# A change to a kernel

A Trainium2 kernel in Tile for eight cores. Each change is traced through the code before it is run; then its result is given, and at the end why.

## The inputs

From the reference program:

~~~python
D_MODEL = 1024
BATCH = 1
SEQ = 1024
DEPTH = 2
ALPHA = (2 * DEPTH) ** 0.25
BETA = (8 * DEPTH) ** -0.25
N_EVEN = (DEPTH + 1) // 2
N_ODD = DEPTH // 2
CHUNK = 128
A_WIDTH = D_MODEL // 2
A_GROUPS = 4
A_GROUP_DIM = A_WIDTH // A_GROUPS
B_HEADS = 8
B_KV_HEADS = 2
B_HEAD_DIM = (D_MODEL // 2) // B_HEADS
CMP_STRIDE = 16
CMP_BLOCK = 2 * CMP_STRIDE
SEL_BLOCK = 64
N_SELECT = 16
WINDOW = 512
Q_BLOCK = 128
N_BUCKETS = 32
MAX_DISTANCE = 1024
CONV_WIDTH = 31
FFN_HIDDEN = ((8 * D_MODEL // 3 + 255) // 256) * 256
PROJ_WIDTH = 2 * A_WIDTH + B_HEADS * B_HEAD_DIM + 6 * B_KV_HEADS * B_HEAD_DIM + 3 * B_HEADS
NEG_INF = -1e30
FORCE = 1e9
kernel_name = "hybrid_gmlp_nsa_conformer_deepnorm"
~~~

The reference program's inputs, by name, type and shape, before any split over the cores:

~~~text
x: bfloat16 [1, 1024, 1024]
rel_bias: bfloat16 [32, 8]
hyb_w_in: bfloat16 [1, 1024, 2328]
hyb_w_out: bfloat16 [1, 1024, 1024]
gmlp_ln_g: bfloat16 [1, 512]
gmlp_ln_b: bfloat16 [1, 512]
gmlp_w_s: bfloat16 [1, 4, 128, 128]
gmlp_b_s: bfloat16 [1, 4, 128]
cmp_pe_k: bfloat16 [1, 32, 64]
cmp_w1_k: bfloat16 [1, 2048, 64]
cmp_w2_k: bfloat16 [1, 64, 64]
cmp_pe_v: bfloat16 [1, 32, 64]
cmp_w1_v: bfloat16 [1, 2048, 64]
cmp_w2_v: bfloat16 [1, 64, 64]
conv_w_in: bfloat16 [1, 1024, 2048]
conv_b_in: bfloat16 [1, 2048]
conv_dw_w: bfloat16 [1, 31, 1024]
conv_dw_b: bfloat16 [1, 1024]
conv_ln_g: bfloat16 [1, 1024]
conv_ln_b: bfloat16 [1, 1024]
conv_w_out: bfloat16 [1, 1024, 1024]
conv_b_out: bfloat16 [1, 1024]
ffn_w_gate: bfloat16 [2, 1024, 2816]
ffn_w_up: bfloat16 [2, 1024, 2816]
ffn_w_down: bfloat16 [2, 2816, 1024]
norm_mix_g: bfloat16 [2, 1024]
norm_mix_b: bfloat16 [2, 1024]
norm_ffn_g: bfloat16 [2, 1024]
norm_ffn_b: bfloat16 [2, 1024]
~~~

## The kernel

This version passes the check below. Lines that stand in the diff are not repeated here, as marked.

~~~python
import numpy as np
import ml_dtypes
import concourse.bass as bass
import concourse.tile as tile
from concourse import mybir
from concourse.masks import make_identity
AF = mybir.ActivationFunctionType
ALU = mybir.AluOpType
AX = mybir.AxisListType
BF = mybir.dt.bfloat16
F32 = mybir.dt.float32
P = 128
D = 1024
T = 1024
HID = 2816
ALPHA = 4 ** 0.25
EPS = 1e-5
MASK = -1e30
FLOOR = -1e29
BUCKET_START = [0, 1, 2, 3, 4, 5, 6, 7, 8, 9, 10, 11, 12, 13, 14, 15, 16, 21, 27, 35, 46, 59, 77, 99,
                128, 166, 216, 280, 363, 470, 609, 790]
WIN = 512
L_S = 1151
L_W = 767
L_C = 2016
OFF_G, OFF_W, OFF_C = 0, L_S, L_S + L_W
L_ALL = 8 * 512
def input_shard_spec():
    return {"rel_bias": (None, ("core_a", "core_b", "hbm"))}
def _one_hot():
    starts = np.array(BUCKET_START)
    oh = np.zeros((33, L_ALL), np.float32)
    def put(off, dists, limit=None):
        for n, d in enumerate(dists):
            if d < 0 or (limit is not None and d >= limit):
                oh[32, off + n] = 1.0
            else:
                oh[np.searchsorted(starts, d, side="right") - 1, off + n] = 1.0
    g = np.arange(L_S) - 127
    w = np.arange(L_W) - 127
    put(OFF_G, g)
    put(OFF_W, w, WIN)
    put(OFF_C, np.arange(L_C) - 1023)
    return oh.astype(ml_dtypes.bfloat16)
def kernel(tc, ins, outs):
    nc = tc.nc
    groups = [list(range(8))]
    pid = nc.partition_id()
    x = ins["x"][0]
    w_in = ins["hyb_w_in"][0]
    oh_dram = nc.inline_tensor(_one_hot(), name="bucket_onehot")
    gtab = nc.dram_tensor("gtab", [8, 512], BF)
    const = tc.alloc_tile_pool(name="const", bufs=1)
    ring = tc.alloc_tile_pool(name="ring", bufs=9)
# ... lines 55 to 64 stand in the diff
    ident_a = const.tile([P, P], BF, name="ident_a")
    nc.vector.tensor_scalar(ident_a[:], ident[:], ALPHA, None, ALU.mult)
    flip = const.tile([P, P], BF, name="flip")
    nc.gpsimd.memset(flip[:], 0.0)
    nc.gpsimd.affine_select(out=flip[:], in_=flip[:], pattern=[[1, P]], compare_op=ALU.not_equal, fill=1.0, base=-127,
# ... lines 70 to 75 stand in the diff
        n = var.shape[-1]
        tmp = work.tile([P, P], F32, name="rs_tmp")
# ... lines 78 to 129 stand in the diff
    w2 = att.tile([P, 64], BF, name="w2")
    nc.scalar.dma_start(w2[0:64, :], ins["cmp_w2_k"][0])
    nc.scalar.dma_start(w2[64:128, :], ins["cmp_w2_v"][0])
# ... lines 133 to 349 stand in the diff
            nc.vector.tensor_tensor(den[:], den[:], gate[:, i, :], ALU.mult)
            acc = work.tile([P, 64], F32, name="acc")
# ... lines 352 to 369 stand in the diff
    def residual(y, xTt, stop=True):
        for k in range(8):
            nc.tensor.matmul(y[:, k * P:(k + 1) * P], xTt[:, k, :], ident_a[:], start=False, stop=stop and k % 4 == 3)
    def ln_stats(y):
        st = work.tile([P, 2, 6], F32, name="st2")
        mv = work.tile([P, 2], F32, name="mv")
        rs = work.tile([P, 1], F32, name="rs")
        for h in range(2):
            nc.vector.bn_stats(st[:, h, :], y[:, h * 512:(h + 1) * 512])
# ... lines 379 to 401 stand in the diff
        def down(c, hT, wd, kts):
            for q in range(kts):
                for h in range(2):
                    nc.tensor.matmul(y[:, h * 512:(h + 1) * 512], hT[:, q, :], wd[:, q, h * 512:(h + 1) * 512],
                                     start=(c == 0 and q == 0), stop=False)
        pend = None
        for c, (lo, n) in enumerate(chunks):
            kts = n // P
            wg = wtile(cols("ffn_w_gate", layer, lo, n), 8, n)
            wu = wtile(cols("ffn_w_up", layer, lo, n), 8, n)
            wd = wtile(wd_src[:, c * 4:c * 4 + kts, :], kts, D)
            pg = psA.tile([P, 512], F32, name="psa", tag="a")
            pu = psA.tile([P, 512], F32, name="psa", tag="a")
# ... lines 415 to 421 stand in the diff
            if pend:
                down(*pend)
            pt = psT.tile([P, 8, P], BF, name="pst", tag="t")
            for q in range(kts):
                nc.tensor.transpose(pt[:, q, :], h[:, q * P:(q + 1) * P], ident[:])
            hT = lat.tile([P, 4, P], BF, name="hT", tag="hT", bufs=2)
            nc.vector.tensor_copy(hT[:, 0:kts, :], pt[:, 0:kts, :])
            pend = (c, hT, wd, kts)
        down(*pend)
        residual(y, xt)
    y = new_y()
    for k in range(8):
# ... lines 434 to 450 stand in the diff
    hg = cv.tile([P, D], BF, name="hg")
    w_ci = [wtile(cols("conv_w_in", 0, c * 512, 512), 8, 512) for c in (0, 2, 1, 3)]
    w_co = [wtile(cols("conv_w_out", 0, c * 512, 512), 8, 512) for c in range(2)]
    for c in range(2):
        pa = psA.tile([P, 512], F32, name="psa", tag="a")
        pg = psA.tile([P, 512], F32, name="psa", tag="a")
        for ps, w, off in ((pg, w_ci[2 * c + 1], 1024 + c * 512), (pa, w_ci[2 * c], c * 512)):
# ... lines 458 to 464 stand in the diff
    for k in range(8):
        nc.tensor.transpose(pt[:, k, :], hg[:, k * P:(k + 1) * P], ident[:])
    hsend = cv.tile([P, 8, 30], BF, name="hsend")
    nc.vector.tensor_copy(hsend[:], pt[:, :, 98:128])
    nc.scalar.copy(hp[:, :, 32:160], pt[:])
    hflat = halo[:].rearrange("p r k t -> p r (k t)")[:, 1:9, :]
    with tc.collective(replica_groups=groups, shared_outs=[hflat], sems=1) as cc:
        (recv,) = cc.sems
        inc = cc.remote_dma_broadcast_einops(hflat, hsend[:].rearrange("p k t -> p (k t)"), remote_sem=recv,
                                             repeat="R p f -> S p R f")
        cc.wait_inc(recv, inc, acquire=[hflat])
    nc.vector.tensor_copy(hp[:, :, 2:32], halo[:, bass.ds(pid, 1), :, :].rearrange("p o k t -> p (o k) t"))
    cps = psY.tile([P, 8, P], F32, name="cps", tag="y")
    cT = cv.tile([P, 8, P], BF, name="cT")
    sq = cv.tile([P, 8, P], BF, name="sq")
    for ct in range(8):
        for tp in range(31):
            nc.tensor.matmul(cps[:, ct, :], diag[ct][:, tp, :], hp[:, ct, 2 + tp:130 + tp], start=(tp == 0), stop=(tp == 30))
        b = prmT[:, rows["conv_dw_b"] + ct:rows["conv_dw_b"] + ct + 1]
# ... lines 484 to 507 stand in the diff
            nc.scalar.activation(sT[:, ct, :], zc[:, ct, :], AF.Silu, bias=b, scale=g)
    y = new_y()
    for h in range(2):
        hs = slice(h * 512, h * 512 + 512)
        nc.tensor.matmul(y[:, hs], ones[0:1, :], brow[:, 2 * D + h * 512:2 * D + h * 512 + 512], start=True, stop=False)
    residual(y, x2, stop=False)
# ... lines 514 to 533 stand in the diff
        cc.wait_inc(recv, inc, acquire=[every[:]])
    nc.sync.dma_start(outs[0][0].rearrange("(r p) f -> p r f", p=P), every[:])
    for pl in (fin, lat, psY, psT, psA, work, ring, const):
        pl.release()
~~~

## The check

Each version is built for the chip and then run in the instruction-level simulator with its race detector on. The run must end, and the outputs must be finite and agree with the reference within bounds. A version can fail by a data race, a semaphore race, a deadlock, NaN or inf, wrong values, a read of memory that it has not written, or a refusal by the build. The simulator fills memory that was never written with NaN and refuses most reads of bytes that still belong to an earlier tile. Tile gives a tile its slot at its first write; tiles of one tag take their slots in the order in which the code first writes them, while other ready work may be reordered; a deadlock over slots is found when the kernel is built.

## Change 1, to the kernel above

~~~diff
--- before.py
+++ after.py
@@ -55,10 +55,14 @@
     work = tc.alloc_tile_pool(name="work", bufs=2)
     psA = tc.alloc_tile_pool(name="psA", bufs=4, space=bass.MemoryType.PSUM)
     psT = tc.alloc_tile_pool(name="psT", bufs=2, space=bass.MemoryType.PSUM)
-    psY = tc.alloc_tile_pool(name="psY", bufs=1, space=bass.MemoryType.PSUM)
-    def wtile(src, kt, n, eng=None):
+    sync_dep = mybir.DependencyInfo(mybir.DependencyClass.Sync, mybir.DependencyReason.DATA)
+    w_dmas = []
+    def wtile(src, kt, n, depth=3):
         t = ring.tile([P, kt, n], BF, name="wt", tag="wt")
-        (eng or nc.sync).dma_start(t[:], src)
+        d = nc.sync.dma_start(t[:], src)
+        if len(w_dmas) >= depth:
+            tc.add_manual_dep(d.ins, w_dmas[-depth].ins.name, sync_dep, reason="bounded prefetch depth")
+        w_dmas.append(d)
         return t
     ident = const.tile([P, P], BF, name="ident")
     make_identity(nc, ident[:])
@@ -70,6 +74,10 @@
                             channel_multiplier=1)
     ones = const.tile([P, P], BF, name="ones")
     nc.vector.memset(ones[:], 1.0)
+    onesf = const.tile([P, P], F32, name="onesf")
+    nc.gpsimd.memset(onesf[:], 1.0)
+    identf = const.tile([P, P], F32, name="identf")
+    nc.vector.tensor_copy(identf[:], ident[:])
     mhalf = const.tile([P, P], F32, name="mhalf")
     nc.gpsimd.memset(mhalf[:], -0.5)
     def rsqrt_to(out, var):
@@ -78,52 +86,75 @@
         nc.vector.tensor_scalar(tmp[:, :n], var, EPS, None, ALU.add)
         nc.gpsimd.tensor_tensor(out, tmp[:, :n], mhalf[:, :n], ALU.pow)
     att = tc.alloc_tile_pool(name="att", bufs=1)
+    psS = tc.alloc_tile_pool(name="psS", bufs=2, space=bass.MemoryType.PSUM)
+    w_in_k = w_in.rearrange("(k p) n -> p k n", p=P)
+    xo = const.tile([P, D], BF, name="xo")
+    nc.sync.dma_start(xo[:], x[bass.ds(pid * P, P), :])
+    w_qkv = [wtile(w_in_k[:, :, lo:lo + n], 8, n) for lo, n in ((1024, 512), (1536, 512), (2048, 280))]
     early = tc.alloc_tile_pool(name="early", bufs=1)
     oh = early.tile([33, L_ALL], BF, name="oh")
     nc.scalar.dma_start(oh[:], oh_dram[:, :])
     tbl = att.tile([33, 1], BF, name="tbl")
     nc.vector.memset(tbl[32:33, :], MASK)
     nc.scalar.dma_start(tbl[0:32, :], ins["rel_bias"][:, :])
-    wq = early.tile([P, 8, 512], BF, name="wq")
-    nc.gpsimd.memset(wq[:, :, 64:128], 0.0)
-    w_in_k = w_in.rearrange("(k p) n -> p k n", p=P)
-    grp = pid // 4
-    nc.scalar.dma_start(wq[:, :, 0:64], w_in_k[:, :, bass.ds(1024 + pid * 64, 64)])
-    for dst, src in enumerate((2, 3, 4, 5, 0, 1)):
-        nc.scalar.dma_start(
-            wq[:, :, 128 + 64 * dst:192 + 64 * dst], w_in_k[:, :, bass.ds(1536 + src * 128 + grp * 64, 64)])
-    nc.scalar.dma_start(wq[:, :, 64:67], w_in_k[:, :, bass.ds(2304 + pid * 3, 3)])
-    xn = [early.tile([P, D], BF, name=f"xn{i}") for i in range(8)]
-    for i in range(8):
-        nc.sync.dma_start(xn[i][:], x[i * P:(i + 1) * P, :])
-    xo = const.tile([P, D], BF, name="xo")
-    nc.sync.dma_start(xo[:], x[bass.ds(pid * P, P), :])
-    prm = const.tile([96, P], BF, name="prm")
-    rows = {}
-    def row(name, ap, n):
-        r = rows.setdefault("_n", 0)
-        nc.scalar.dma_start(prm[r:r + n, :], ap)
-        rows[name] = r
-        rows["_n"] = r + n
-    for nm in ("norm_mix_g", "norm_mix_b", "norm_ffn_g", "norm_ffn_b"):
-        row(nm, ins[nm].rearrange("l (k p) -> (l k) p", p=P), 16)
-    for nm in ("conv_ln_g", "conv_ln_b", "conv_dw_b"):
-        row(nm, ins[nm].rearrange("l (k p) -> (l k) p", p=P), 8)
-    row("gmlp_b_s", ins["gmlp_b_s"][0], 4)
-    n_rows = rows["_n"]
-    dwr = [const.tile([124, P], BF, name=f"dwr{i}") for i in range(2)]
-    dw_rows = ins["conv_dw_w"][0].rearrange("t (k p) -> (t k) p", p=P)
-    for i in range(2):
-        nc.scalar.dma_start(dwr[i][:], dw_rows[i * 124:(i + 1) * 124, :])
-    brow = const.tile([1, 3 * D], BF, name="brow")
-    nc.scalar.dma_start(brow[:, 0:2 * D], ins["conv_b_in"][:, :])
-    nc.scalar.dma_start(brow[:, 2 * D:3 * D], ins["conv_b_out"][:, :])
-    gln = const.tile([P, 2, 512], BF, name="gln")
-    nc.scalar.dma_start(gln[:, 0, :], ins["gmlp_ln_g"][0:1, :].broadcast_to([P, 512]))
-    nc.scalar.dma_start(gln[:, 1, :], ins["gmlp_ln_b"][0:1, :].broadcast_to([P, 512]))
-    fln = const.tile([P, 2, D], BF, name="fln")
-    wsn = att.tile([P, 4, P], BF, name="wsn")
-    nc.scalar.dma_start(wsn[:], ins["gmlp_w_s"][0].rearrange("g t s -> t g s"))
+    def cols(name, layer, lo, n):
+        return ins[name][layer].rearrange("(k p) n -> p k n", p=P)[:, :, lo:lo + n]
+    w_uv = [None, None]
+    w_uv[1] = wtile(w_in_k[:, :, 512:1024], 8, 512)
+    def transpose_into(dst, src, n):
+        pt = psT.tile([P, 8, P], BF, name="pst", tag="t")
+        for k in range(n):
+            nc.tensor.transpose(pt[:, k, :], src[:, k * P:(k + 1) * P], ident[:])
+        nc.vector.tensor_copy(dst, pt[:, 0:n, :])
+    xoT = const.tile([P, 8, P], BF, name="xoT")
+    transpose_into(xoT[:], xo, 8)
+    K_S, K_W, K_C, V_C, Q_, V_S, V_W, G_, BLK = 0, 64, 128, 192, 256, 320, 385, 450, 456
+    send = att.tile([P, 8, BLK], BF, name="send")
+    rcv = att.tile([P, 8, BLK], BF, name="rcv")
+    nc.gpsimd.memset(send[:, :, V_S + 64:V_S + 65], 1.0)
+    nc.gpsimd.memset(send[:, :, V_W + 64:BLK], 1.0)
+    for c, n in ((0, 512), (1, 512), (2, 280)):
+        ps = psA.tile([P, 512], F32, name="psa", tag="a")
+        for k in range(8):
+            nc.tensor.matmul(ps[:, 0:n], xoT[:, k, :], w_qkv[c][:, k, :], start=(k == 0), stop=(k == 7))
+        if c == 0:
+            nc.vector.tensor_scalar(send[:, :, Q_:Q_ + 64], ps[:].rearrange("p (s d) -> p s d", s=8), 0.125, None, ALU.mult)
+        else:
+            for q, off in enumerate((K_C, V_C, K_S, V_S) if c == 1 else (K_W, V_W)):
+                dst = send[:, :, off:off + 64].rearrange("p (g s) d -> p g s d", g=2)
+                src = ps[:, q * P:(q + 1) * P].rearrange("p (g d) -> p g d", g=2).unsqueeze(2).broadcast_to([P, 2, 4, 64])
+                if q % 2:
+                    nc.vector.tensor_copy(dst, src)
+                else:
+                    nc.scalar.copy(dst, src)
+        if c == 2:
+            nc.vector.tensor_copy(send[:, :, G_:G_ + 3], ps[:, 256:280].rearrange("p (s d) -> p s d", s=8))
+    with tc.collective(replica_groups=groups, shared_outs=[rcv[:]], sems=1) as cc:
+        (recv,) = cc.sems
+        inc = cc.remote_dma_broadcast_einops(rcv[:], send[:], remote_sem=recv, rearrange="R p S f -> S p R f")
+        cc.wait_inc(recv, inc, acquire=[rcv[:]])
+    for b in range(2):
+        ps = psA.tile([P, 512], F32, name="psa", tag="a")
+        for r in range(4):
+            c = b * 4 + r
+            nc.tensor.matmul(ps[32 * r:32 * r + 1, :], tbl[:], oh[:, c * 512:(c + 1) * 512], start=True, stop=True,
+                             tile_position=(0, 32 * r))
+        gs = work.tile([P, 512], BF, name="gs")
+        for r in range(4):
+            nc.scalar.copy(gs[32 * r:32 * r + 1, :], ps[32 * r:32 * r + 1, :])
+            nc.gpsimd.dma_start(gtab[b * 4 + r:b * 4 + r + 1, :], gs[32 * r:32 * r + 1, :])
+    gflat = gtab[:, :].flatten()
+    def toeplitz(off, parts, step, n):
+        a = gflat[off:off + n].unsqueeze(0).broadcast_to([parts, n])
+        v = [list(p) for p in a.ap]
+        v[0] = [step, parts]
+        return bass.AP(tensor=a.tensor, offset=a.offset, ap=v)
+    tab_s = att.tile([P, T], BF, name="tab_s")
+    tab_w = att.tile([P, 640], BF, name="tab_w")
+    tab_c = att.tile([63, T], BF, name="tab_c")
+    nc.gpsimd.dma_start(tab_s[:], toeplitz(OFF_G, P, 1, T))
+    nc.gpsimd.dma_start(tab_w[:], toeplitz(OFF_W, P, 1, 640))
+    nc.gpsimd.dma_start(tab_c[:], toeplitz(OFF_C, 63, 16, T))
     w1 = att.tile([P, 32, 64], BF, name="w1")
     nc.scalar.dma_start(w1[0:64], ins["cmp_w1_k"][0].rearrange("(l d) o -> d l o", d=64))
     nc.scalar.dma_start(w1[64:128], ins["cmp_w1_v"][0].rearrange("(l d) o -> d l o", d=64))
@@ -133,217 +164,166 @@
     pe = att.tile([32, 2, 64], BF, name="pe")
     nc.scalar.dma_start(pe[:, 0, :], ins["cmp_pe_k"][0])
     nc.scalar.dma_start(pe[:, 1, :], ins["cmp_pe_v"][0])
-    def cols(name, layer, lo, n):
-        return ins[name][layer].rearrange("(k p) n -> p k n", p=P)[:, :, lo:lo + n]
-    w_uv = [wtile(w_in_k[:, :, c * 512:(c + 1) * 512], 8, 512) for c in range(2)]
+    w_uv[0] = wtile(w_in_k[:, :, 0:512], 8, 512)
+    gln = const.tile([P, 2, 512], BF, name="gln")
+    nc.scalar.dma_start(gln[:, 0, :], ins["gmlp_ln_g"][0:1, :].broadcast_to([P, 512]))
+    nc.scalar.dma_start(gln[:, 1, :], ins["gmlp_ln_b"][0:1, :].broadcast_to([P, 512]))
+    wsn = att.tile([P, 4, P], BF, name="wsn")
+    nc.scalar.dma_start(wsn[:], ins["gmlp_w_s"][0].rearrange("g t s -> t g s"))
+    prm = const.tile([32, P], BF, name="prm")
+    rows = {}
+    def row(name, ap, n):
+        r = rows.setdefault("_n", 0)
+        nc.scalar.dma_start(prm[r:r + n, :], ap)
+        rows[name] = r
+        rows["_n"] = r + n
+    row("gmlp_b_s", ins["gmlp_b_s"][0], 4)
+    for nm in ("conv_ln_g", "conv_ln_b", "conv_dw_b"):
+        row(nm, ins[nm].rearrange("l (k p) -> (l k) p", p=P), 8)
+    n_rows = rows["_n"]
+    dwr = [const.tile([124, P], BF, name=f"dwr{i}") for i in range(2)]
+    dw_rows = ins["conv_dw_w"][0].rearrange("t (k p) -> (t k) p", p=P)
+    for i in range(2):
+        nc.scalar.dma_start(dwr[i][:], dw_rows[i * 124:(i + 1) * 124, :])
     w_o = [wtile(cols("hyb_w_out", 0, c * 512, 512), 8, 512) for c in range(2)]
+    brow = const.tile([1, 3 * D], BF, name="brow")
+    nc.scalar.dma_start(brow[:, 0:2 * D], ins["conv_b_in"][:, :])
+    nc.scalar.dma_start(brow[:, 2 * D:3 * D], ins["conv_b_out"][:, :])
+    gb = {}
+    for layer in range(2):
+        for which in ("norm_mix", "norm_ffn"):
+            t = const.tile([P, 2, D], BF, name=f"{which}{layer}")
+            for j, sfx in enumerate(("_g", "_b")):
+                nc.scalar.dma_start(t[:, j, :], ins[which + sfx][layer:layer + 1, :].broadcast_to([P, D]))
+            gb[which, layer] = t
     chunks = [(c * 512, min(512, HID - c * 512)) for c in range(6)]
-    for b in range(2):
+    prmT = const.tile([P, 32], F32, name="prmT")
+    dwT = const.tile([P, 31, 8], F32, name="dwT")
+    wsT = att.tile([P, 4, P], BF, name="wsT")
+    uv = []
+    for c in (1, 0):
         ps = psA.tile([P, 512], F32, name="psa", tag="a")
-        for r in range(4):
-            c = b * 4 + r
-            nc.tensor.matmul(ps[32 * r:32 * r + 1, :], tbl[:], oh[:, c * 512:(c + 1) * 512], start=True, stop=True,
-                             tile_position=(0, 32 * r))
-        gs = work.tile([P, 512], BF, name="gs")
-        for r in range(4):
-            nc.vector.tensor_copy(gs[32 * r:32 * r + 1, :], ps[32 * r:32 * r + 1, :])
-            nc.scalar.dma_start(gtab[b * 4 + r:b * 4 + r + 1, :], gs[32 * r:32 * r + 1, :])
-    gflat = gtab[:, :].flatten()
-    def toeplitz(off, parts, step, n):
-        a = gflat[off:off + n].unsqueeze(0).broadcast_to([parts, n])
-        v = [list(p) for p in a.ap]
-        v[0] = [step, parts]
-        return bass.AP(tensor=a.tensor, offset=a.offset, ap=v)
-    tab_s = att.tile([P, T], BF, name="tab_s")
-    tab_w = att.tile([P, 640], BF, name="tab_w")
-    tab_c = att.tile([63, T], BF, name="tab_c")
-    nc.scalar.dma_start(tab_s[:], toeplitz(OFF_G, P, 1, T))
-    nc.scalar.dma_start(tab_w[:], toeplitz(OFF_W, P, 1, 640))
-    nc.scalar.dma_start(tab_c[:], toeplitz(OFF_C, 63, 16, T))
-    xT = att.tile([P, 8, T], BF, name="xT")
+        for k in range(8):
+            nc.tensor.matmul(ps[:], xoT[:, k, :], w_uv[c][:, k, :], start=(k == 0), stop=(k == 7))
+        t = att.tile([P, 512], F32, name=f"uv{c}")
+        nc.scalar.activation(t[:], ps[:], AF.Gelu_apprx_tanh)
+        uv.insert(0, t)
+    k_T = att.tile([P, T], BF, name="k_T")
+    kv_c = att.tile([P, T + 32], BF, name="kv_c")
+    q_s = att.tile([P, T], BF, name="q_s")
+    q_w = att.tile([P, T], BF, name="q_w")
+    nc.gpsimd.memset(q_s[64:128, :], 0.0)
+    nc.gpsimd.memset(q_w[0:64, :], 0.0)
+    pt = psT.tile([P, 8, P], BF, name="pst", tag="t")
     for i in range(8):
-        pt = psT.tile([P, 8, P], BF, name="pst", tag="t")
-        for k in range(8):
-            nc.tensor.transpose(pt[:, k, :], xn[i][:, k * P:(k + 1) * P], ident[:])
-        if i % 2:
-            nc.vector.tensor_copy(xT[:, :, i * P:(i + 1) * P], pt[:])
-        else:
-            nc.scalar.copy(xT[:, :, i * P:(i + 1) * P], pt[:])
-    xoT = const.tile([P, 8, P], BF, name="xoT")
-    pt = psT.tile([P, 8, P], BF, name="pst", tag="t")
-    for k in range(8):
-        nc.tensor.transpose(pt[:, k, :], xo[:, k * P:(k + 1) * P], ident[:])
-    nc.vector.tensor_copy(xoT[:], pt[:])
-    qT = att.tile([64, T], BF, name="qT")
-    gT = att.tile([P, T], BF, name="gT")
-    kv_s = att.tile([P, T], BF, name="kv_s")
-    kv_w = att.tile([P, T], BF, name="kv_w")
-    kv_c = att.tile([P, T + 32], BF, name="kv_c")
+        nc.tensor.transpose(pt[0:64, i, :], rcv[:, i, Q_:Q_ + 64], ident[:], tile_position=(0, 0))
+        nc.tensor.transpose(pt[64:128, i, :], rcv[:, i, Q_:Q_ + 64], ident[:], tile_position=(0, 64))
+    nc.vector.tensor_copy(q_s[0:64, :], pt[0:64].rearrange("p a b -> p (a b)"))
+    nc.scalar.copy(q_w[64:128, :], pt[64:128].rearrange("p a b -> p (a b)"))
+    pt = psT.tile([P, 8, P], BF, name="pst", tag="t")
+    for i in range(8):
+        nc.tensor.transpose(pt[:, i, :], rcv[:, i, K_S:K_S + P], ident[:])
+    nc.vector.tensor_copy(k_T[:, 0:512], pt[:, 0:4].rearrange("p a b -> p (a b)"))
+    nc.scalar.copy(k_T[:, 512:1024], pt[:, 4:8].rearrange("p a b -> p (a b)"))
+    pt = psT.tile([P, 8, P], BF, name="pst", tag="t")
+    for i in range(8):
+        nc.tensor.transpose(pt[:, i, :], rcv[:, i, K_C:K_C + P], ident[:])
+    nc.scalar.copy(kv_c[:, 0:T], pt[:].rearrange("p a b -> p (a b)"))
     pt = psT.tile([P, 8, P], BF, name="pst", tag="t")
     nc.tensor.transpose(pt[:, 0, 0:32], pe[:].rearrange("p a b -> p (a b)"), ident[0:32, 0:32])
     nc.vector.tensor_copy(kv_c[:, T:T + 32], pt[:, 0, 0:32])
-    for half in range(2):
-        hs = slice(half * 512, half * 512 + 512)
-        for ct, dst in ((3, kv_c), (0, None), (1, kv_s), (2, kv_w)):
-            ps = psA.tile([P, 512], F32, name="psa", tag="a")
-            for k in range(8):
-                nc.tensor.matmul(ps[:], wq[:, k, ct * P:(ct + 1) * P], xT[:, k, hs], start=(k == 0), stop=(k == 7))
-            if dst is None:
-                nc.vector.tensor_scalar(qT[:, hs], ps[0:64, :], 0.125, None, ALU.mult)
-                nc.scalar.activation(gT[64:128, hs], ps[64:128, :], AF.Tanh, scale=0.5)
-            elif ct == 1:
-                nc.vector.tensor_copy(dst[:, hs], ps[:])
-            else:
-                nc.scalar.copy(dst[:, hs], ps[:])
     gate = att.tile([P, 8, 3], F32, name="gate")
-    pt = psT.tile([P, 8, P], BF, name="pst", tag="t")
-    for i in range(8):
-        nc.tensor.transpose(pt[:, i, 0:64], gT[64:128, i * P:(i + 1) * P], ident[64:128, 64:128])
-    nc.vector.tensor_scalar(gate[:], pt[:, :, 0:3], 0.5, 0.5, ALU.mult, ALU.add)
-    vaug = {}
-    for nm, kv in (("s", kv_s), ("w", kv_w)):
-        va = att.tile([P, 8, 65], BF, name=f"v_{nm}")
-        nc.gpsimd.memset(va[:, :, 64:65], 1.0)
-        pt = psT.tile([P, 8, P], BF, name="pst", tag="t")
-        for i in range(8):
-            nc.tensor.transpose(pt[:, i, :], kv[:, i * P:(i + 1) * P], ident[:])
-        nc.vector.tensor_copy(va[:, :, 0:64], pt[:, :, 64:128])
-        vaug[nm] = va
+    nc.scalar.activation(gate[:], rcv[:, :, G_:G_ + 3], AF.Tanh, scale=0.5)
+    nc.vector.tensor_scalar(gate[:], gate[:], 0.5, 0.5, ALU.mult, ALU.add)
+    m_all = {nm: att.tile([P, 8], F32, name=f"m_{nm}") for nm in "csw"}
+    negm = {nm: att.tile([P, 8], BF, name=f"neg_{nm}") for nm in "csw"}
+    junk = att.tile([P, 512], BF, name="junk")
+    def backward(top, w):
+        a = k_T[:, top - w + 1:top + 1]
+        v = [list(p) for p in a.ap]
+        v[-1] = [-1, w]
+        return bass.AP(tensor=a.tensor, offset=a.offset + w - 1, ap=v)
+    def row_max(i):
+        ti = slice(i * P, (i + 1) * P)
+        for nm, qq, tab, n in (("s", q_s, tab_s, (i + 1) * P), ("w", q_w, tab_w, min(i + 1, 5) * P)):
+            m = m_all[nm]
+            for lo in range(0, n, 512):
+                w = min(512, n - lo)
+                ps = psS.tile([P, 512], F32, name="pss", tag="s")
+                nc.tensor.matmul(ps[:, 0:w], qq[:, ti], backward((i + 1) * P - 1 - lo, w), start=True, stop=True)
+                nc.vector.tensor_tensor_reduce(junk[:, 0:w], ps[:, 0:w], tab[:, lo:lo + w], 1.0,
+                                               m[:, i:i + 1] if lo else FLOOR, ALU.add, ALU.max, m[:, i:i + 1])
+    def negate(nm, sl):
+        nc.vector.tensor_scalar(negm[nm][:, sl], m_all[nm][:, sl], FLOOR, -1.0, ALU.max, ALU.mult)
+    def scores(kT, np_, qq, qlo, qhi, bias, nm):
+        ps = psA.tile([P, 512], F32, name="psa", tag="a")
+        n = qhi - qlo
+        nc.tensor.matmul(ps[0:np_, 0:n], kT, qq[:, qlo:qhi], start=True, stop=False)
+        nc.tensor.matmul(ps[0:np_, 0:n], flip[0:np_, 128 - np_:128], bias, start=False, stop=False)
+        for o in range(0, n, P):
+            i = (qlo + o) // P
+            nc.tensor.matmul(ps[0:np_, o:o + P], negm[nm][:, i:i + 1].broadcast_to([P, np_]), ident[:],
+                             start=False, stop=(o + P >= n))
+        return ps
+    for i in range(4):
+        row_max(i)
+    negate("s", slice(0, 4))
+    negate("w", slice(0, 4))
     ps = psA.tile([P, 512], F32, name="psa", tag="a")
-    for half in range(2):
-        pr = slice(64 * half, 64 * half + 64)
-        for l in range(32):
+    for l in range(32):
+        for half in range(2):
+            pr = slice(64 * half, 64 * half + 64)
             nc.tensor.matmul(ps[pr, 0:65], w1[pr, l, :], kv_c[pr, l:l + 1025:16], start=(l == 0), stop=(l == 31),
                              tile_position=(64 * half, 64 * half))
     cb = att.tile([P, 1], F32, name="cb")
     nc.vector.tensor_copy(cb[:], ps[:, 64:65])
     h1 = att.tile([P, 63], BF, name="h1")
     nc.scalar.activation(h1[:], ps[:, 0:63], AF.Gelu_apprx_tanh, bias=cb[:])
-    kcT = att.tile([64, 63], BF, name="kcT")
+    kcT = att.tile([P, 63], BF, name="kcT")
     v_c = att.tile([63, 65], BF, name="v_c")
+    nc.gpsimd.memset(kcT[64:128, :], 0.0)
     nc.gpsimd.memset(v_c[:, 64:65], 1.0)
     ps = psA.tile([P, 512], F32, name="psa", tag="a")
     nc.tensor.matmul(ps[0:64, 0:63], w2[0:64, :], h1[0:64, :], start=True, stop=True)
-    nc.vector.tensor_copy(kcT[:], ps[0:64, 0:63])
+    nc.vector.tensor_copy(kcT[0:64, :], ps[0:64, 0:63])
     ps = psA.tile([P, 512], F32, name="psa", tag="a")
     nc.tensor.matmul(ps[0:63, 0:64], h1[64:128, :], w2[64:128, :], start=True, stop=True)
     nc.vector.tensor_copy(v_c[:, 0:64], ps[0:63, 0:64])
-    prmT = const.tile([P, 96], F32, name="prmT")
-    dwT = const.tile([P, 31, 8], F32, name="dwT")
-    pt = psT.tile([P, 8, P], BF, name="pst", tag="t")
-    nc.tensor.transpose(pt[:, 0, 0:n_rows], prm[0:n_rows, :], ident[0:n_rows, 0:n_rows])
-    nc.vector.tensor_copy(prmT[:, 0:n_rows], pt[:, 0, 0:n_rows])
-    pt = psT.tile([P, 8, P], BF, name="pst", tag="t")
-    for i in range(2):
-        nc.tensor.transpose(pt[:, i, 0:124], dwr[i][:], ident[0:124, 0:124])
-        nc.vector.tensor_scalar(dwT[:].rearrange("p t k -> p (t k)")[:, i * 124:(i + 1) * 124], pt[:, i, 0:124], 0.5, None, ALU.mult)
-    wsT = att.tile([P, 4, P], BF, name="wsT")
-    pt = psT.tile([P, 8, P], BF, name="pst", tag="t")
-    for g in range(4):
-        nc.tensor.transpose(pt[:, g, :], wsn[:, g, :], ident[:])
-    nc.vector.tensor_copy(wsT[:], pt[:, 0:4, :])
-    nc.gpsimd.affine_select(out=wsT[:], in_=wsT[:], pattern=[[0, 4], [1, P]], compare_op=ALU.is_ge, fill=0.0, base=0,
-                            channel_multiplier=-1)
-    uv = []
-    for c in range(2):
-        ps = psA.tile([P, 512], F32, name="psa", tag="a")
-        for k in range(8):
-            nc.tensor.matmul(ps[:], xoT[:, k, :], w_uv[c][:, k, :], start=(k == 0), stop=(k == 7))
-        t = att.tile([P, 512], F32 if c else BF, name=f"uv{c}")
-        nc.scalar.activation(t[:], ps[:], AF.Gelu_apprx_tanh)
-        uv.append(t)
-    st = work.tile([P, 6], F32, name="st1")
-    mv = work.tile([P, 2], F32, name="mv")
-    rs = work.tile([P, 1], F32, name="rs")
-    nc.vector.bn_stats(st[:], uv[1][:])
-    nc.vector.bn_aggr(mv[:], st[:])
-    rsqrt_to(rs[:], mv[:, 1:2])
-    vz = att.tile([P, 512], BF, name="vz")
-    nc.vector.tensor_scalar(vz[:], uv[1][:], mv[:, 0:1], rs[:], ALU.subtract, ALU.mult)
-    nc.vector.tensor_tensor(vz[:], vz[:], gln[:, 0, :], ALU.mult)
-    nc.vector.tensor_tensor(vz[:], vz[:], gln[:, 1, :], ALU.add)
-    ps = psA.tile([P, 512], F32, name="psa", tag="a")
-    for g in range(4):
-        nc.tensor.matmul(ps[:, g * P:(g + 1) * P], wsT[:, g, :], vz[:, g * P:(g + 1) * P], start=True, stop=True)
-    cat = att.tile([P, D], BF, name="cat")
-    r0 = rows["gmlp_b_s"]
-    for g in range(4):
-        gs_ = slice(g * P, (g + 1) * P)
-        nc.vector.scalar_tensor_tensor(cat[:, gs_], ps[:, gs_], prmT[:, r0 + g:r0 + g + 1], uv[0][:, gs_], ALU.add, ALU.mult)
-    catT = const.tile([P, 8, P], BF, name="catT")
-    pt = psT.tile([P, 8, P], BF, name="pst", tag="t")
-    for k in range(4):
-        nc.tensor.transpose(pt[:, k, :], cat[:, k * P:(k + 1) * P], ident[:])
-    nc.scalar.copy(catT[:, 0:4, :], pt[:, 0:4, :])
-    m_s = att.tile([P, 8], F32, name="m_s")
-    m_w = att.tile([P, 8], F32, name="m_w")
-    m_c = att.tile([P, 8], F32, name="m_c")
-    junk = att.tile([P, T], BF, name="junk")
     ps = psA.tile([P, 8, 64], F32, name="psa", tag="a")
     for i in range(8):
         ti = slice(i * P, (i + 1) * P)
-        nc.tensor.matmul(ps[:, i, 0:63], qT[:, ti], kcT[:], start=True, stop=False)
+        nc.tensor.matmul(ps[:, i, 0:63], q_s[:, ti], kcT[:], start=True, stop=False)
         nc.tensor.matmul(ps[:, i, 0:63], tab_c[:, ti], flip[0:63, 65:128], start=False, stop=True)
-    nc.vector.tensor_reduce(m_c[:], ps[:, :, 0:63], AX.X, ALU.max)
-    def backward(kv, top, w):
-        a = kv[0:64, top - w + 1:top + 1]
-        v = [list(p) for p in a.ap]
-        v[-1] = [-1, w]
-        return bass.AP(tensor=a.tensor, offset=a.offset + w - 1, ap=v)
-    for i in range(8):
-        ti = slice(i * P, (i + 1) * P)
-        for kv, m, tab, k0 in ((kv_s, m_s, tab_s, 0), (kv_w, m_w, tab_w, max(0, (i - 4) * P))):
-            n = (i + 1) * P - k0
-            top = (i + 1) * P - 1
-            first = True
-            for lo in range(0, n, 512):
-                w = min(512, n - lo)
-                ps = psA.tile([P, 512], F32, name="psa", tag="a")
-                nc.tensor.matmul(ps[:, 0:w], qT[:, ti], backward(kv, top - lo, w), start=True, stop=True)
-                nc.vector.tensor_tensor_reduce(
-                    junk[:, 0:w], ps[:, 0:w], tab[:, lo:lo + w], 1.0,
-                    FLOOR if first else m[:, i:i + 1], ALU.add, ALU.max, m[:, i:i + 1])
-                first = False
-    negm = {}
-    for nm, m in (("c", m_c), ("s", m_s), ("w", m_w)):
-        t = att.tile([P, 8], BF, name=f"neg_{nm}")
-        nc.vector.tensor_scalar(t[:], m[:], FLOOR, -1.0, ALU.max, ALU.mult)
-        negm[nm] = t
+    nc.vector.tensor_reduce(m_all["c"][:], ps[:, :, 0:63], AX.X, ALU.max)
+    negate("c", slice(0, 8))
     o_all = const.tile([P, 8, 64], BF, name="o_all")
     early.release()
     prob = tc.alloc_tile_pool(name="prob", bufs=1)
-    def scores(kT, np_, qlo, qhi, bias, nm):
-        ps = psA.tile([P, 512], F32, name="psa", tag="a")
-        n = qhi - qlo
-        nc.tensor.matmul(ps[0:np_, 0:n], kT, qT[:, qlo:qhi], start=True, stop=False)
-        nc.tensor.matmul(ps[0:np_, 0:n], flip[0:np_, 128 - np_:128], bias, start=False, stop=False)
-        for o in range(0, n, P):
-            i = (qlo + o) // P
-            nc.tensor.matmul(ps[0:np_, o:o + P], negm[nm][:, i:i + 1].broadcast_to([P, np_]), ident[:],
-                             start=False, stop=(o + P >= n))
-        return ps
-    for H in range(2):
+    pr = {}
+    def prob_c(H):
         q0 = 512 * H
         pc = prob.tile([63, 512], BF, name="pc", tag="pc")
-        ps = scores(kcT[:], 63, q0, q0 + 512, tab_c[:, q0:q0 + 512], "c")
+        ps = scores(kcT[:], 63, q_s, q0, q0 + 512, tab_c[:, q0:q0 + 512], "c")
         nc.scalar.activation(pc[:], ps[0:63, :], AF.Exp)
-        pr = {}
-        for nm, kv, tab in (("s", kv_s, tab_s), ("w", kv_w, tab_w)):
-            j_lo = 0 if nm == "s" else max(0, 4 * H - 4)
-            for j in range(j_lo, 4 * H + 4):
-                lo = max(q0, j * P)
-                hi = q0 + 512 if nm == "s" else min(q0 + 512, (j + 5) * P)
-                ps = scores(kv[0:64, j * P:(j + 1) * P], P, lo, hi, tab[:, lo - j * P:hi - j * P], nm)
-                pj = prob.tile([P, 512], BF, name=f"p{nm}{j}", tag=f"p{nm}{j}")
-                nc.scalar.activation(pj[:, lo - q0:hi - q0], ps[:, 0:hi - lo], AF.Exp)
-                pr[nm, j] = pj
+        pr["c"] = pc
+    def prob_kv(H, nm, j):
+        q0 = 512 * H
+        qq, tab = (q_s, tab_s) if nm == "s" else (q_w, tab_w)
+        lo = max(q0, j * P)
+        hi = q0 + 512 if nm == "s" else min(q0 + 512, (j + 5) * P)
+        ps = scores(k_T[:, j * P:(j + 1) * P], P, qq, lo, hi, tab[:, lo - j * P:hi - j * P], nm)
+        pj = prob.tile([P, 512], BF, name=f"p{nm}{j}", tag=f"p{nm}{j}")
+        nc.scalar.activation(pj[:, lo - q0:hi - q0], ps[:, 0:hi - lo], AF.Exp)
+        pr[nm, j] = pj
+    def outputs(H):
+        q0 = 512 * H
         for i in range(4 * H, 4 * H + 4):
             cs = slice(i * P - q0, i * P - q0 + P)
             po = psT.tile([P, 3, 65], F32, name="po", tag="t")
-            nc.tensor.matmul(po[:, 0, :], pc[:, cs], v_c[:], start=True, stop=True)
-            for b, nm, j_lo in ((1, "s", 0), (2, "w", max(0, i - 4))):
+            nc.tensor.matmul(po[:, 0, :], pr["c"][:, cs], v_c[:], start=True, stop=True)
+            for b, nm, j_lo, vo in ((1, "s", 0, V_S), (2, "w", max(0, i - 4), V_W)):
                 for j in range(j_lo, i + 1):
-                    nc.tensor.matmul(po[:, b, :], pr[nm, j][:, cs], vaug[nm][:, j, :], start=(j == j_lo), stop=(j == i))
+                    nc.tensor.matmul(po[:, b, :], pr[nm, j][:, cs], rcv[:, j, vo:vo + 65], start=(j == j_lo), stop=(j == i))
             den = work.tile([P, 3], F32, name="den")
             nc.vector.tensor_scalar(den[:], po[:, :, 64], 1e-30, None, ALU.max)
             nc.vector.reciprocal(den[:], den[:])
@@ -352,18 +332,65 @@
             nc.vector.tensor_scalar(acc[:], po[:, 0, 0:64], den[:, 0:1], None, ALU.mult)
             nc.vector.scalar_tensor_tensor(acc[:], po[:, 1, 0:64], den[:, 1:2], acc[:], ALU.mult, ALU.add)
             nc.vector.scalar_tensor_tensor(o_all[:, i, :], po[:, 2, 0:64], den[:, 2:3], acc[:], ALU.mult, ALU.add)
+    row_max(4)
+    prob_c(0)
+    for n in range(4):
+        prob_kv(0, "s", n)
+        prob_kv(0, "w", n)
+        if n < 3:
+            row_max(5 + n)
+    outputs(0)
+    for nm in "sw":
+        negate(nm, slice(4, 8))
+    prob_c(1)
+    for j in range(8):
+        prob_kv(1, "s", j)
+        prob_kv(1, "w", j)
+    outputs(1)
     b_all = const.tile([P, 8, 64], BF, name="b_all")
     with tc.collective(replica_groups=groups, shared_outs=[b_all[:]], sems=1) as cc:
         (recv,) = cc.sems
         inc = cc.remote_dma_broadcast_einops(b_all[:], o_all[:], remote_sem=recv, rearrange="R p S f -> S p R f")
         cc.wait_inc(recv, inc, acquire=[b_all[:]])
     pt = psT.tile([P, 8, P], BF, name="pst", tag="t")
-    bflat = b_all[:].rearrange("p h d -> p (h d)")
-    for k in range(4):
-        nc.tensor.transpose(pt[:, k, :], bflat[:, k * P:(k + 1) * P], ident[:])
-    nc.vector.tensor_copy(catT[:, 4:8, :], pt[:, 0:4, :])
+    nc.tensor.transpose(pt[:, 0, 0:n_rows], prm[0:n_rows, :], ident[0:n_rows, 0:n_rows])
+    nc.vector.tensor_copy(prmT[:, 0:n_rows], pt[:, 0, 0:n_rows])
+    pt = psT.tile([P, 8, P], BF, name="pst", tag="t")
+    for g in range(4):
+        nc.tensor.transpose(pt[:, g, :], wsn[:, g, :], ident[:])
+    nc.vector.tensor_copy(wsT[:], pt[:, 0:4, :])
+    nc.gpsimd.affine_select(out=wsT[:], in_=wsT[:], pattern=[[0, 4], [1, P]], compare_op=ALU.is_ge, fill=0.0, base=0,
+                            channel_multiplier=-1)
+    st = work.tile([P, 6], F32, name="st1")
+    mv = work.tile([P, 2], F32, name="mv")
+    rs = work.tile([P, 1], F32, name="rs")
+    nc.vector.bn_stats(st[:], uv[1][:])
+    nc.vector.bn_aggr(mv[:], st[:])
+    rsqrt_to(rs[:], mv[:, 1:2])
+    vf = att.tile([P, 512], F32, name="vf")
+    vz = att.tile([P, 512], BF, name="vz")
+    nc.vector.scalar_tensor_tensor(vf[:], uv[1][:], mv[:, 0:1], gln[:, 0, :], ALU.subtract, ALU.mult)
+    nc.vector.scalar_tensor_tensor(vz[:], vf[:], rs[:], gln[:, 1, :], ALU.mult, ALU.add)
+    ps = psA.tile([P, 512], F32, name="psa", tag="a")
+    for g in range(4):
+        nc.tensor.matmul(ps[:, g * P:(g + 1) * P], wsT[:, g, :], vz[:, g * P:(g + 1) * P], start=True, stop=True)
+    cat = att.tile([P, 512], BF, name="cat")
+    r0 = rows["gmlp_b_s"]
+    for g in range(4):
+        gs_ = slice(g * P, (g + 1) * P)
+        nc.vector.scalar_tensor_tensor(cat[:, gs_], ps[:, gs_], prmT[:, r0 + g:r0 + g + 1], uv[0][:, gs_], ALU.add, ALU.mult)
+    catT = const.tile([P, 8, P], BF, name="catT")
+    transpose_into(catT[:, 0:4, :], cat, 4)
+    pt = psT.tile([P, 8, P], BF, name="pst", tag="t")
+    for i in range(2):
+        nc.tensor.transpose(pt[:, i, 0:124], dwr[i][:], ident[0:124, 0:124])
+        nc.vector.tensor_scalar(dwT[:].rearrange("p t k -> p (t k)")[:, i * 124:(i + 1) * 124], pt[:, i, 0:124], 0.5, None,
+                                ALU.mult)
+    transpose_into(catT[:, 4:8, :], b_all[:].rearrange("p h d -> p (h d)"), 4)
     prob.release()
+    psS.release()
     att.release()
+    psY = tc.alloc_tile_pool(name="psY", bufs=1, space=bass.MemoryType.PSUM)
     lat = tc.alloc_tile_pool(name="lat", bufs=1)
     def new_y():
         return psY.tile([P, D], F32, name="y", tag="y")
@@ -379,23 +406,19 @@
         nc.vector.bn_aggr(mv[:], st[:])
         rsqrt_to(rs[:], mv[:, 1:2])
         return mv, rs
-    def ln_T(y, gname, bname, layer):
+    def ln_T(y, which, layer):
         mv, rs = ln_stats(y)
-        z = lat.tile([P, D], BF, name="z", tag="z")
-        nb = work.tile([P, 1], F32, name="nb")
-        nc.vector.scalar_tensor_tensor(nb[:], mv[:, 0:1], -1.0, rs[:], ALU.mult, ALU.mult)
-        nc.vector.tensor_scalar(z[:, 0:512], y[:, 0:512], mv[:, 0:1], rs[:], ALU.subtract, ALU.mult)
-        nc.scalar.activation(z[:, 512:1024], y[:, 512:1024], AF.Identity, bias=nb[:], scale=rs[:])
-        pt = psT.tile([P, 8, P], BF, name="pst", tag="t")
+        t = lat.tile([P, D], F32, name="lnt", tag="lnt")
+        xb = lat.tile([P, D], BF, name="lnx", tag="lnx")
         xt = lat.tile([P, 8, P], BF, name="xt", tag="xt", bufs=2)
-        for k in range(8):
-            nc.tensor.transpose(pt[:, k, :], z[:, k * P:(k + 1) * P], ident[:])
-            g = prmT[:, rows[gname] + 8 * layer + k:rows[gname] + 8 * layer + k + 1]
-            b = prmT[:, rows[bname] + 8 * layer + k:rows[bname] + 8 * layer + k + 1]
-            if k % 2:
-                nc.vector.tensor_scalar(xt[:, k, :], pt[:, k, :], g, b, ALU.mult, ALU.add)
-            else:
-                nc.scalar.activation(xt[:, k, :], pt[:, k, :], AF.Identity, bias=b, scale=g)
+        for h in range(2):
+            hs = slice(h * 512, h * 512 + 512)
+            nc.vector.scalar_tensor_tensor(t[:, hs], y[:, hs], mv[:, 0:1], gb[which, layer][:, 0, hs], ALU.subtract, ALU.mult)
+            nc.vector.scalar_tensor_tensor(xb[:, hs], t[:, hs], rs[:], gb[which, layer][:, 1, hs], ALU.mult, ALU.add)
+            pt = psT.tile([P, 8, P], BF, name="pst", tag="t")
+            for k in range(4):
+                nc.tensor.transpose(pt[:, k, :], xb[:, (4 * h + k) * P:(4 * h + k + 1) * P], ident[:])
+            (nc.vector.tensor_copy if h else nc.scalar.copy)(xt[:, 4 * h:4 * h + 4, :], pt[:, 0:4, :])
         return xt
     def ffn(xt, layer, y):
         wd_src = ins["ffn_w_down"][layer].rearrange("(k p) n -> p k n", p=P)
@@ -415,7 +438,7 @@
             for ps, w in ((pg, wg), (pu, wu)):
                 for k in range(8):
                     nc.tensor.matmul(ps[:, 0:n], xt[:, k, :], w[:, k, :], start=(k == 0), stop=(k == 7))
-            sg = lat.tile([P, 512], BF, name="sg", tag="sg", bufs=2)
+            sg = lat.tile([P, 512], F32, name="sg", tag="sg", bufs=2)
             nc.scalar.activation(sg[:, 0:n], pg[:, 0:n], AF.Silu)
             h = lat.tile([P, 512], BF, name="h", tag="h", bufs=2)
             nc.vector.tensor_tensor(h[:, 0:n], sg[:, 0:n], pu[:, 0:n], ALU.mult)
@@ -434,17 +457,17 @@
         for h in range(2):
             nc.tensor.matmul(y[:, h * 512:(h + 1) * 512], catT[:, k, :], w_o[h][:, k, :], start=(k == 0), stop=False)
     residual(y, xoT)
-    x1 = ln_T(y, "norm_mix_g", "norm_mix_b", 0)
-    y = new_y()
-    ffn(x1, 0, y)
-    x2 = ln_T(y, "norm_ffn_g", "norm_ffn_b", 0)
+    x1 = ln_T(y, "norm_mix", 0)
     cv = tc.alloc_tile_pool(name="cv", bufs=1)
     diag = []
     for ct in range(8):
         dg = cv.tile([P, 31, P], BF, name=f"dg{ct}")
-        nc.gpsimd.tensor_tensor(dg[:], ident[:].unsqueeze(1).broadcast_to([P, 31, P]),
+        (nc.vector if ct in (1, 3, 5, 7, 6) else nc.gpsimd).tensor_tensor(dg[:], ident[:].unsqueeze(1).broadcast_to([P, 31, P]),
                                 dwT[:, :, ct:ct + 1].broadcast_to([P, 31, P]), ALU.mult)
         diag.append(dg)
+    y = new_y()
+    ffn(x1, 0, y)
+    x2 = ln_T(y, "norm_ffn", 0)
     halo = cv.tile([P, 9, 8, 30], BF, name="halo")
     nc.gpsimd.memset(halo[:, 0], 0.0)
     hp = cv.tile([P, 8, 160], BF, name="hp")
@@ -458,7 +481,7 @@
             nc.tensor.matmul(ps[:], ones[0:1, :], brow[:, off:off + 512], start=True, stop=False)
             for k in range(8):
                 nc.tensor.matmul(ps[:], x2[:, k, :], w[:, k, :], start=False, stop=(k == 7))
-        th = lat.tile([P, 512], BF, name="th", tag="sg", bufs=2)
+        th = lat.tile([P, 512], F32, name="th", tag="sg", bufs=2)
         nc.scalar.activation(th[:], pg[:], AF.Tanh, scale=0.5)
         nc.vector.scalar_tensor_tensor(hg[:, c * 512:(c + 1) * 512], th[:], 1.0, pa[:], ALU.add, ALU.mult)
     pt = psT.tile([P, 8, P], BF, name="pst", tag="t")
@@ -484,24 +507,29 @@
         nc.vector.tensor_scalar(cT[:, ct, :], cps[:, ct, :], b, None, ALU.add)
         nc.scalar.activation(sq[:, ct, :], cps[:, ct, :], AF.Square, bias=b)
     sm = psA.tile([P, 512], F32, name="psa", tag="a")
-    sv = psA.tile([P, 512], F32, name="psa", tag="a")
     for ct in range(8):
-        nc.tensor.matmul(sm[:, 0:P], ones[:], cT[:, ct, :], start=(ct == 0), stop=(ct == 7))
-        nc.tensor.matmul(sv[:, 0:P], ones[:], sq[:, ct, :], start=(ct == 0), stop=(ct == 7))
-    mean = cv.tile([P, P], F32, name="mean")
-    var = cv.tile([P, P], F32, name="var")
-    rst = cv.tile([P, P], F32, name="rst")
-    nc.vector.tensor_scalar(mean[:], sm[:, 0:P], 1.0 / D, None, ALU.mult)
-    nc.vector.tensor_tensor(var[:], mean[:], mean[:], ALU.mult)
-    nc.vector.scalar_tensor_tensor(var[:], sv[:, 0:P], 1.0 / D, var[:], ALU.mult, ALU.subtract)
+        nc.tensor.matmul(sm[:, 0:1], cT[:, ct, :], ones[:, 0:1], start=(ct == 0), stop=(ct == 7))
+    for ct in range(8):
+        nc.tensor.matmul(sm[:, 1:2], sq[:, ct, :], ones[:, 0:1], start=(ct == 0), stop=(ct == 7))
+    mom = cv.tile([P, 2], F32, name="mom")
+    var = cv.tile([P, 1], F32, name="var")
+    rst = cv.tile([P, 1], F32, name="rst")
+    nc.vector.tensor_scalar(mom[:], sm[:, 0:2], 1.0 / D, None, ALU.mult)
+    nc.vector.tensor_tensor(var[:], mom[:, 0:1], mom[:, 0:1], ALU.mult)
+    nc.vector.tensor_tensor(var[:], mom[:, 1:2], var[:], ALU.subtract)
     nc.vector.tensor_scalar(var[:], var[:], 0.0, None, ALU.max)
     rsqrt_to(rst[:], var[:])
+    mrow = cv.tile([P, 2, P], F32, name="mrow")
+    nc.vector.tensor_scalar(mrow[:, 0, :], identf[:], mom[:, 0:1], None, ALU.mult)
+    nc.vector.tensor_scalar(mrow[:, 1, :], identf[:], rst[:], None, ALU.mult)
+    bc = psA.tile([P, 2, P], F32, name="bcst", tag="a")
+    nc.tensor.matmul(bc[:].rearrange("p a b -> p (a b)"), onesf[:], mrow[:].rearrange("p a b -> p (a b)"), start=True, stop=True)
     sT = cv.tile([P, 8, P], BF, name="sT")
     zc = cv.tile([P, 8, P], F32, name="zc")
     for q in range(2):
         s4 = slice(4 * q, 4 * q + 4)
-        nc.vector.tensor_tensor(zc[:, s4, :], cT[:, s4, :], mean[:].unsqueeze(1).broadcast_to([P, 4, P]), ALU.subtract)
-        nc.vector.tensor_tensor(zc[:, s4, :], zc[:, s4, :], rst[:].unsqueeze(1).broadcast_to([P, 4, P]), ALU.mult)
+        nc.vector.tensor_tensor(zc[:, s4, :], cT[:, s4, :], bc[:, 0, :].unsqueeze(1).broadcast_to([P, 4, P]), ALU.subtract)
+        nc.vector.tensor_tensor(zc[:, s4, :], zc[:, s4, :], bc[:, 1, :].unsqueeze(1).broadcast_to([P, 4, P]), ALU.mult)
         for ct in range(4 * q, 4 * q + 4):
             g = prmT[:, rows["conv_ln_g"] + ct:rows["conv_ln_g"] + ct + 1]
             b = prmT[:, rows["conv_ln_b"] + ct:rows["conv_ln_b"] + ct + 1]
@@ -514,20 +542,19 @@
     for k in range(8):
         for h in range(2):
             nc.tensor.matmul(y[:, h * 512:(h + 1) * 512], sT[:, k, :], w_co[h][:, k, :], start=False, stop=(k == 7))
-    x3 = ln_T(y, "norm_mix_g", "norm_mix_b", 1)
+    x3 = ln_T(y, "norm_mix", 1)
     cv.release()
     fin = tc.alloc_tile_pool(name="fin", bufs=1)
     y = new_y()
     ffn(x3, 1, y)
-    nc.scalar.dma_start(fln[:, 0, :], ins["norm_ffn_g"][1:2, :].broadcast_to([P, D]))
-    nc.scalar.dma_start(fln[:, 1, :], ins["norm_ffn_b"][1:2, :].broadcast_to([P, D]))
     mv, rs = ln_stats(y)
     zf = fin.tile([P, D], F32, name="zf")
     mine = fin.tile([P, D], BF, name="mine")
     every = fin.tile([P, 8, D], BF, name="every")
-    nc.vector.tensor_scalar(zf[:], y[:], mv[:, 0:1], rs[:], ALU.subtract, ALU.mult)
-    nc.vector.tensor_tensor(zf[:], zf[:], fln[:, 0, :], ALU.mult)
-    nc.vector.tensor_tensor(mine[:], zf[:], fln[:, 1, :], ALU.add)
+    for h in range(2):
+        hs = slice(h * 512, h * 512 + 512)
+        nc.vector.scalar_tensor_tensor(zf[:, hs], y[:, hs], mv[:, 0:1], gb["norm_ffn", 1][:, 0, hs], ALU.subtract, ALU.mult)
+        nc.vector.scalar_tensor_tensor(mine[:, hs], zf[:, hs], rs[:], gb["norm_ffn", 1][:, 1, hs], ALU.mult, ALU.add)
     with tc.collective(replica_groups=groups, shared_outs=[every[:]], sems=1) as cc:
         (recv,) = cc.sems
         inc = cc.remote_dma_broadcast_einops(every[:], mine[:], remote_sem=recv, repeat="R p f -> S p R f")
~~~

### Trace

1. Hunks in order.
 - Pools: `psY` moves later; `wtile` gains a manual dependency, `depth=3`.
 - `const`: adds `onesf`, `identf`. `att` stays; `psS` (2 banks) is new; `xo` and `w_qkv` load first.
 - Projection: each core projects its own 128 rows, fills `send`, and a new collective fills `rcv`; `wq`, `xn`, `xT` go.
 - `prm` shrinks to 32 rows; `fln` becomes four `gb` tiles in `const`.
 - Attention: `k_T`, zero-padded `q_s`/`q_w`, `row_max`, `prob_c`, `prob_kv`, `outputs`.
 - gMLP moves after the output collective; `psS` is released, then `psY` allocated.
 - `ln_T`: `lnt` (F32) and `lnx` replace `z`; `sg`/`th` become F32.
 - Conv: `diag` moves before the FFN and is split over two engines; statistics use `mom`, `mrow`, `bc`. The final norm uses `gb`.

2. PSUM. `psA` 4 + `psT` 2 + `psS` 2 makes 8 banks. After `psS.release()`, `psY` takes [P,1024] F32, 4096 bytes, or 2 banks. `po` is 3*65*4 = 780 bytes; `bcst` is 1024 bytes. All fit, and the releases nest.

3. Ring. Can a weight slot wait for ever? The order is three `w_qkv`, `w_uv[1]`, `w_uv[0]`, two `w_o`: 7 of 9 slots. The first `wg`, `wu` take 8 and 9; `wd` takes the slot of `w_qkv[0]`, whose matmuls depend on nothing later. The fourth load depends on the first load's DMA, the last load on the one three before it. Every edge points backwards, so no cycle forms.

4. `send` columns. K_S 0, K_W 64, K_C 128, V_C 192, Q 256, V_S 320–383, one at 384, V_W 385–448, memset 449–455, gates 450–452. The gate copy follows the memset in code on the same tile, so it is ordered and wins. Column 449 stays 1.0 as the denominator. Every one of the 456 columns is written before the send.

5. Sources. c=1 covers 1536–2047: K_C, V_C, K_S, V_S, 128 each. c=2 covers 2048–2327: K_W, V_W, then 24 gates from 2304. The old order `(2, 3, 4, 5, 0, 1)` put blocks 2,3 in the selected, 4,5 in the window and 0,1 in the compressed tensors, which agrees. The `g s` view with broadcast 4 sends group s//4 to head s, matching `grp = pid // 4`. `cc.wait_inc(..., acquire=[rcv[:]])` stands before every read of `rcv`.

6. Queries and keys. Are halves of `q_s` and `q_w` unwritten? The memsets cover `q_s[64:128]` and `q_w[0:64]`; copies cover the rest. `k_T` rows 0–63 hold K_S and 64–127 K_W, so a full contraction picks the right keys, and `kcT[64:128]` is zeroed. For i=0 `row_max` takes one 128 slice; for i=7 the `s` branch takes 512 twice, the second seeded by the first maximum, and `w` takes 512 then 128 (n=640). `negate` on 0–3 precedes `prob_c(0)`'s scores; `negm["c"]` is filled for 0–7; 4–7 are negated before `prob_c(1)`.

7. Probabilities. At H=1, j=0, `w` covers 512–640; at j=7 it covers 896–1024. `outputs(1)` for i=4 reads j 0–4 and for i=7 `w` reads 3–7, all written. `ps0` has one slot: its second write waits for the reads in `outputs(0)`.

8. Compression matmuls alternate halves: row tiles 0 and 64, outputs at partitions 0–63 and 64–127 of one bank. The Trainium skill's page on PSUM reports the collision of row tiles as measured for one bank and quadrant; these quadrants differ. Groups in different quadrants also keep separate `has_written` bits, so each `start` clears only its own half.

9. Conv statistics. `sm[:, 0:1]` finishes its eight matmuls before column 1 starts, and a start clears bits, not data. `identf` times a per-token column is diagonal; `onesf` against it repeats the token row on all partitions, as `zc` needs. The final norm reads `gb["norm_ffn", 1]`, loaded early.

10. SBUF during the conv, when `const`, `ring`, `work`, `lat`, `cv` are allocated together. Does the growth fit?
 - `const`: four bf16 squares 1024, three F32 squares 1536, `xo`, `xoT`, `gln`, `catT` 8192, `prm` 256, `dwr` 512, `brow` 6144, `gb` 4*4096 = 16384, `prmT` 128, `dwT` 992, `o_all`+`b_all` 2048: 37216.
 - `ring`: 9*8192 = 73728.
 - `work`: (512 + 1024 + 256 + 64 + 4*32)*2 = 3968.
 - `lat`: `lnt` 4096, `lnx` 2048, `xt` 4096, `sg` 4096, `h` 2048, `hT` 2048: 18432.
 - `cv`: `dg` 8*7936 = 63488, `halo` 4320, `hp` 2560, `hg` 2048, `hsend` 480, `cT`+`sq` 4096, three small 96, `mrow` 1024, `sT` 2048, `zc` 4096: 84256.
 Sum: 217600 bytes per partition.

11. The limit. The Trainium skill's page on SBUF gives 224 KiB active on trn2 less 16 KiB for the descriptor scratch, about 208 KiB, or 212992 bytes. The sum exceeds that by 4608. The same count for the old version is 24160 + 73728 + 4032 + 12288 + 84672 = 198880, which fits. The growth is `gb` for `fln` (+12288), two F32 squares (+1024), `lnt`/`lnx` for `z` (+4096) and F32 `sg` (+2048), less small savings. Could any of it be absent then? `gb` and `catT` are in `const` to the end; `lat` serves `x3 = ln_T(...)` before `cv.release()`. Nothing printed frees them.

12. Attention phase for comparison: 37216 + 73728 + 3968, `att` about 45 KB and `prob` 17408, about 177 KB; this fits.

13. Weighing. Dataflow, slots, banks and indices close. The one open fault is the space for `cv` on top of `lat`: certain on every schedule if the usable size is 208 KiB, and met at build. The forecast is a refusal for space, with doubt only because 217600 lies below the full 224 KiB.

Verdict before the run: the build refuses it (chance of passing: 38 in 100).

### Result

The version was refused by the build.

~~~text
ValueError: Not enough space for pool "cv" with 82.28125 kb per partition, max_allocated=0 in MemoryType.SB. There was 77.625 kb per partition left
Pool allocated at kernel.py:535
~~~

## Trying a fix

Steps 10 and 11 found this fault: `cv` asks for 82.28125 KiB, the trace's 84256 bytes, and 77.625 KiB, or 79488 bytes, remain. A repair must free 4768 bytes outside `cv`: `xo` and `gln` are dead before `att.release()`, and `lnt` is consumed by halves.

~~~diff
--- before.py
+++ after.py
@@ -89,5 +89,5 @@
     psS = tc.alloc_tile_pool(name="psS", bufs=2, space=bass.MemoryType.PSUM)
     w_in_k = w_in.rearrange("(k p) n -> p k n", p=P)
-    xo = const.tile([P, D], BF, name="xo")
+    xo = att.tile([P, D], BF, name="xo")
     nc.sync.dma_start(xo[:], x[bass.ds(pid * P, P), :])
     w_qkv = [wtile(w_in_k[:, :, lo:lo + n], 8, n) for lo, n in ((1024, 512), (1536, 512), (2048, 280))]
@@ -166,5 +166,5 @@
     nc.scalar.dma_start(pe[:, 1, :], ins["cmp_pe_v"][0])
     w_uv[0] = wtile(w_in_k[:, :, 0:512], 8, 512)
-    gln = const.tile([P, 2, 512], BF, name="gln")
+    gln = att.tile([P, 2, 512], BF, name="gln")
     nc.scalar.dma_start(gln[:, 0, :], ins["gmlp_ln_g"][0:1, :].broadcast_to([P, 512]))
     nc.scalar.dma_start(gln[:, 1, :], ins["gmlp_ln_b"][0:1, :].broadcast_to([P, 512]))
@@ -409,11 +409,11 @@
     def ln_T(y, which, layer):
         mv, rs = ln_stats(y)
-        t = lat.tile([P, D], F32, name="lnt", tag="lnt")
         xb = lat.tile([P, D], BF, name="lnx", tag="lnx")
         xt = lat.tile([P, 8, P], BF, name="xt", tag="xt", bufs=2)
         for h in range(2):
             hs = slice(h * 512, h * 512 + 512)
-            nc.vector.scalar_tensor_tensor(t[:, hs], y[:, hs], mv[:, 0:1], gb[which, layer][:, 0, hs], ALU.subtract, ALU.mult)
-            nc.vector.scalar_tensor_tensor(xb[:, hs], t[:, hs], rs[:], gb[which, layer][:, 1, hs], ALU.mult, ALU.add)
+            t = lat.tile([P, 512], F32, name="lnt", tag="lnt")
+            nc.vector.scalar_tensor_tensor(t[:], y[:, hs], mv[:, 0:1], gb[which, layer][:, 0, hs], ALU.subtract, ALU.mult)
+            nc.vector.scalar_tensor_tensor(xb[:, hs], t[:], rs[:], gb[which, layer][:, 1, hs], ALU.mult, ALU.add)
             pt = psT.tile([P, 8, P], BF, name="pst", tag="t")
             for k in range(4):
~~~

Each of the three savings is 2048 bytes, so 85632 bytes stand free and `cv` leaves 1376. The attention phase keeps its total, since 4096 bytes only move from `const` to `att`. The second half of `lnt` waits for one read that precedes it on the same engine, so no slot cycle arises. The remaining doubt is a race or wrong value that the refusal hid, for instance in the new exchange or the alternating compression matmuls. Chance of passing: 77 in 100.

The patched version passed the check.

The patched version passed, so the build places `cv` and the later pools, and the simulator finds the rest correct. The patch cures the fault; it was not run on a chip. No hunk was tested alone. It gives up the whole-row `lnt`: its second half waits for the first to be read. The try's "must free 4768 bytes outside `cv`" is too strong: space saved inside `cv` would count equally. `prm` and `dwr` could also move to `att`.

## Why change 1 failed

The deciding rule comes from the message: a pool must fit beside the pools not yet released. The kernel before the change carries the same `dg`, `halo` and `zc`. What protected it was its smaller total, 198880 bytes by the trace's count, with a shorter `const` and `lat` beside `cv`.

On a chip. The build refuses this version, so no program exists and nothing reaches a chip.

The trace in hindsight. The forecast before the run was right, and steps 10 and 11 decided it. The overshoot of 4608 in step 11 rests on the 208 KiB of the Trainium skill's SBUF page; the message implies 160 bytes more, and nothing printed tells whether the limit is lower or the other pools take more. The doubt in step 13, whether the full 224 KiB could be used, is settled: it cannot. The refused build did not test the doubts closed in steps 3 to 9. The patched version passed with those lines kept, apart from the pools that hold `xo` and `gln`.

To carry over. When a change enlarges a pool or keeps one allocated longer, add up in bytes, for each later pool, that pool and every pool still allocated when it is opened, and compare with the usable size per partition rather than the full 224 KiB.
